# Rescheduling of the RWKV recurrence, attention and LoRA steps over the quarters on the tensor and vector engines, with the PSUM placement that goes with it

A Trainium2 kernel in raw Bass, reviewed for correctness before it was run.

## The reference

~~~python
import jax, jax.numpy as jnp
from jax import lax
import numpy as np
D_MODEL = 2048
BATCH = 1
SEQ = 1024
DEPTH = 1
D_MIX = D_MODEL
HEAD_DIM = 64
RWKV_WIDTH = D_MIX // 2
RWKV_HEADS = RWKV_WIDTH // HEAD_DIM
DECAY_LORA = 64
ICLR_LORA = 64
ATTN_WIDTH = D_MIX - RWKV_WIDTH
ATTN_Q_HEADS = ATTN_WIDTH // HEAD_DIM
GQA_GROUP = 8
ATTN_KV_HEADS = ATTN_Q_HEADS // GQA_GROUP
KV_WIDTH = ATTN_KV_HEADS * HEAD_DIM
WINDOW = 128
BLOCK = 128
RMS_EPS = 1e-5
LNX_EPS = 64e-5
NEG_INF = -1e30
RWKV_COLS = 4 * RWKV_WIDTH + DECAY_LORA + ICLR_LORA
ATTN_COLS = 2 * ATTN_WIDTH + 2 * KV_WIDTH
IN_COLS = RWKV_COLS + ATTN_COLS
kernel_name = "hymba_rwkv7_swa_sink_alibi_block"
def rmsnorm(x, gain):
    xf = x.astype(jnp.float32)
    y = xf * lax.rsqrt(jnp.mean(xf * xf, axis=-1, keepdims=True) + RMS_EPS)
    return (y * gain.astype(jnp.float32)).astype(x.dtype)
def token_shift_lerp(p, mu):
    prev = jnp.pad(p[:, :-1], ((0, 0), (1, 0), (0, 0)))
    return p + (prev - p) * mu
def rwkv7_scan(r, decay, k, v, kk, a):
    B, T, H, N = r.shape
    b = kk * a
    xs = tuple(jnp.swapaxes(t, 0, 1) for t in (r, decay, k, v, kk, b))
    def step(S, inp):
        r_t, w_t, k_t, v_t, kk_t, b_t = inp
        sa = -jnp.einsum('bhvk,bhk->bhv', S, kk_t)
        S = S * w_t[:, :, None, :] + sa[..., None] * b_t[:, :, None, :] + v_t[..., None] * k_t[:, :, None, :]
        y = jnp.einsum('bhvk,bhk->bhv', S, r_t)
        return S, y
    S0 = jnp.zeros((B, H, N, N), jnp.float32)
    _, ys = lax.scan(step, S0, xs)
    return jnp.swapaxes(ys, 0, 1)
def rwkv7_group(p, mu, w0, w_up, a0, a_up, k_k, k_a, r_k, lnx_gain, lnx_bias):
    B, T, _ = p.shape
    H, N = RWKV_HEADS, HEAD_DIM
    p = token_shift_lerp(p, mu)
    cuts = [RWKV_WIDTH, 2 * RWKV_WIDTH, 3 * RWKV_WIDTH, 3 * RWKV_WIDTH + DECAY_LORA,
            3 * RWKV_WIDTH + DECAY_LORA + ICLR_LORA]
    r, k, v, wd, ad, g = jnp.split(p, cuts, axis=-1)
    w_log = -jax.nn.softplus(-(w0 + jnp.tanh(wd) @ w_up)) - 0.5
    decay = jnp.exp(-jnp.exp(w_log))
    a = jax.nn.sigmoid(a0 + ad @ a_up)
    kk = (k * k_k).reshape(B, T, H, N)
    kk = kk / jnp.maximum(jnp.linalg.norm(kk, axis=-1, keepdims=True), 1e-12)
    k = k * (1.0 + (a - 1.0) * k_a)
    rh, kh, vh = (t.reshape(B, T, H, N) for t in (r, k, v))
    y = rwkv7_scan(rh, decay.reshape(B, T, H, N), kh, vh, kk, a.reshape(B, T, H, N))
    mean = jnp.mean(y, axis=-1, keepdims=True)
    var = jnp.mean(jnp.square(y - mean), axis=-1, keepdims=True)
    y = ((y - mean) * lax.rsqrt(var + LNX_EPS)).reshape(B, T, RWKV_WIDTH) * lnx_gain + lnx_bias
    bonus = jnp.sum(rh * kh * r_k, axis=-1, keepdims=True) * vh
    y = y + bonus.reshape(B, T, RWKV_WIDTH)
    return y * jax.nn.silu(g)
def alibi_slopes(n_heads):
    h = jnp.arange(1, n_heads + 1, dtype=jnp.float32)
    return jnp.exp2(-8.0 * h / n_heads)
def swa_sink_alibi_group(p, sinks):
    B, T, _ = p.shape
    nb = T // BLOCK
    cuts = [ATTN_WIDTH, ATTN_WIDTH + KV_WIDTH, ATTN_WIDTH + 2 * KV_WIDTH]
    q, k, v, g = jnp.split(p, cuts, axis=-1)
    qb = q.reshape(B, nb, BLOCK, ATTN_KV_HEADS, GQA_GROUP, HEAD_DIM)
    def band(t):
        tb = t.reshape(B, nb, BLOCK, ATTN_KV_HEADS, HEAD_DIM)
        prev = jnp.concatenate([jnp.zeros_like(tb[:, :1]), tb[:, :-1]], axis=1)
        return jnp.concatenate([prev, tb], axis=2)
    kw, vw = band(k), band(v)
    s = jnp.einsum('bnqhgd,bnkhd->bnhgqk', qb, kw) * (HEAD_DIM ** -0.5)
    qi = jnp.arange(BLOCK)[:, None]
    kj = jnp.arange(2 * BLOCK)[None, :]
    dist = BLOCK + qi - kj
    blk = jnp.arange(nb)[:, None, None]
    valid = (dist >= 0) & (dist < WINDOW) & ((blk - 1) * BLOCK + kj[None] >= 0)
    slopes = alibi_slopes(ATTN_Q_HEADS).reshape(ATTN_KV_HEADS, GQA_GROUP)
    s = s - slopes[:, :, None, None] * dist.astype(jnp.float32)
    s = jnp.where(valid[None, :, None, None], s, NEG_INF)
    sink = jnp.broadcast_to(sinks.reshape(ATTN_KV_HEADS, GQA_GROUP)[None, None, :, :, None, None],
                            s.shape[:-1] + (1,))
    prob = jax.nn.softmax(jnp.concatenate([s, sink], axis=-1), axis=-1)[..., :-1]
    o = jnp.einsum('bnhgqk,bnkhd->bnqhgd', prob, vw).reshape(B, T, ATTN_WIDTH)
    return o * jax.nn.silu(g)
def setup_inputs(seed: int = 0) -> dict:
    key = jax.random.key(seed)
    ks = jax.random.split(key, 20)
    f32 = jnp.float32
    L = DEPTH
    x = jax.random.normal(ks[0], (BATCH, SEQ, D_MODEL), f32)
    norm_gain = 1.0 + 0.05 * jax.random.normal(ks[1], (L, D_MODEL), f32)
    w_in = jax.random.normal(ks[2], (L, D_MODEL, IN_COLS), f32) * D_MODEL ** -0.5
    mu_rwkv = jax.random.uniform(ks[3], (L, RWKV_COLS), f32)
    w0 = jax.random.uniform(ks[4], (L, RWKV_WIDTH), f32, minval=-4.0, maxval=1.0)
    w_up = jax.random.normal(ks[5], (L, DECAY_LORA, RWKV_WIDTH), f32) * 0.5 * DECAY_LORA ** -0.5
    a0 = 0.5 * jax.random.normal(ks[6], (L, RWKV_WIDTH), f32)
    a_up = jax.random.normal(ks[7], (L, ICLR_LORA, RWKV_WIDTH), f32) * 0.5 * ICLR_LORA ** -0.5
    k_k = 0.85 + 0.05 * jax.random.normal(ks[8], (L, RWKV_WIDTH), f32)
    k_a = 1.0 + 0.05 * jax.random.normal(ks[9], (L, RWKV_WIDTH), f32)
    r_k = -0.04 + 0.02 * jax.random.normal(ks[10], (L, RWKV_HEADS, HEAD_DIM), f32)
    lnx_gain = 1.0 + 0.05 * jax.random.normal(ks[11], (L, RWKV_WIDTH), f32)
    lnx_bias = 0.01 * jax.random.normal(ks[12], (L, RWKV_WIDTH), f32)
    attn_sinks = 0.5 * jax.random.normal(ks[13], (L, ATTN_Q_HEADS), f32)
    w_out = jax.random.normal(ks[14], (L, D_MIX, D_MODEL), f32) * D_MIX ** -0.5
    final_gain = 1.0 + 0.05 * jax.random.normal(ks[15], (D_MODEL,), f32)
    return {"x": x, "norm_gain": norm_gain, "w_in": w_in, "mu_rwkv": mu_rwkv, "w0": w0,
            "w_up": w_up, "a0": a0, "a_up": a_up, "k_k": k_k, "k_a": k_a, "r_k": r_k,
            "lnx_gain": lnx_gain, "lnx_bias": lnx_bias, "attn_sinks": attn_sinks,
            "w_out": w_out, "final_gain": final_gain}
def reference(x, norm_gain, w_in, mu_rwkv, w0, w_up, a0, a_up, k_k, k_a, r_k,
              lnx_gain, lnx_bias, attn_sinks, w_out, final_gain):
    f32 = jnp.float32
    for l in range(DEPTH):
        h = rmsnorm(x, norm_gain[l])
        proj = (h @ w_in[l]).astype(f32)
        p_rwkv, p_attn = proj[..., :RWKV_COLS], proj[..., RWKV_COLS:]
        y_rwkv = rwkv7_group(p_rwkv, mu_rwkv[l].astype(f32), w0[l].astype(f32),
                             w_up[l].astype(f32), a0[l].astype(f32), a_up[l].astype(f32),
                             k_k[l].astype(f32), k_a[l].astype(f32), r_k[l].astype(f32),
                             lnx_gain[l].astype(f32), lnx_bias[l].astype(f32))
        y_attn = swa_sink_alibi_group(p_attn, attn_sinks[l].astype(f32))
        mix = jnp.concatenate([y_rwkv, y_attn], axis=-1).astype(x.dtype)
        x = x + mix @ w_out[l]
    return rmsnorm(x, final_gain)
_drawn_inputs = setup_inputs
def setup_inputs(seed=0):
    import zlib
    import numpy as np
    out = dict(_drawn_inputs(seed))
    spreads = {}
    factors = {'w_up': 4.345,
     'k_k': 32.098,
     'k_a': 3.496,
     'r_k': 4.218,
     'lnx_gain': 3.563,
     'lnx_bias': 26.272,
     'attn_sinks': 6.888}
    for name, (base, spread) in spreads.items():
        noise = np.random.default_rng([zlib.crc32(name.encode()), seed]).standard_normal(out[name].shape)
        drawn = base * np.exp(spread * noise) if base else spread * noise
        out[name] = __import__('jax').numpy.asarray(drawn.astype(out[name].dtype))
    for name, factor in factors.items():
        out[name] = (out[name] * factor).astype(out[name].dtype)
    return out
~~~

## The kernel before

This version passed the check below.

Parts that the change does not touch are left out, as marked.

~~~python
import math
from contextlib import ExitStack
import concourse.bass as bass
import numpy as np
from concourse import mybir
F32 = mybir.dt.float32
F32R = mybir.dt.float32r
U8 = mybir.dt.uint8
ALU = mybir.AluOpType
ACT = mybir.ActivationFunctionType
AX = mybir.AxisListType.X
P = 128
T = 1024
D = 2048
KC = D // P
HD = 64
PAIRS = 8
HEADS = 2 * PAIRS
LORA = 64
RW = PAIRS * P
AW = PAIRS * P
KVW = 2 * HD
RWKV_COLS = 4 * RW + 2 * LORA
TILES = (RWKV_COLS + 2 * AW + 2 * KVW) // P
C = 64
BT = 128
SUB = 16
HALF = T // 2
NB = HALF // BT
NCH = HALF // C
BH = 2 * NB
QK = KC // 4
DECAY = math.exp(-0.5)
RMS_EPS = 1e-5
LNX_EPS = 64e-5
PRE = 3
PER = 6
SPAN = 4 * PER
INTERVALS = 2 * PAIRS
# ... lines 40 to 42 left out
SEQS = OUT1 + KC
QUARTERS = 4 * SEQS
FIRST = (0, H1, OUT0, OUT1)
RAW, SPLIT, STAGE, SECOND = 3, 5, 5, 3
TAIL = 38
BLOCK_STEP = C * C + C
K_T, V_T, Q_T, GA_T, R_T, G_T = range(6)
PAR = ["mu_r", "mu_k", "mu_v", "mu_g", "w0", "a0", "k_k", "k_a", "r_k", "gain", "bias"]
NPAR = len(PAR)
CONSTS = {}
# ... lines 53 to 57 left out
CONST_COLS = _at
# ... lines 59 to 77 left out
def tile_of(i, t):
    return base(i) // 4 + t
def us_rows(c):
    return slice(C, 2 * C) if c == 0 else slice(0, C)
def vs_rows(c):
# ... lines 83 to 85 left out
TURNS = ((0, 0), (1, 1), (0, 1), (1, 0))
def many(ap, n):
    return ap.unsqueeze(1).broadcast_to([ap.shape[0], n, ap.shape[1]])
def program(nc, io, scr):
    with ExitStack() as ctx:
        def sb(name, shape, dt=F32):
            return ctx.enter_context(nc.sbuf_tensor(name, shape, dt))
        def sem(name):
            return ctx.enter_context(nc.semaphore(name))
# ... lines 95 to 170 left out
        psum = ctx.enter_context(nc.psum_tensor("psum", [P, 8, HALF], F32))
# ... lines 172 to 217 left out
        BY_POOL = 5
# ... lines 219 to 225 left out
        def diagonal(name):
            places = scr[name].rearrange("(p r) -> p r", r=BLOCK_STEP * SUB // C)[:, 0:SUB * C]
            return places.rearrange("p (s t) -> p s t", t=C)[:, :, 0:SUB]
        def current(gq):
            return [(j, gq - base(j)) for j in range(INTERVALS + 1) if 0 <= gq - base(j) < TAIL]
        def chunk_group(gq):
# ... lines 232 to 236 left out
        with nc.Block() as block:
            @block.sync
            def _(sp):
# ... lines 240 to 273 left out
                def recurrence(i, at):
# ... lines 275 to 280 left out
                    if at == 3:
                        sp.wait_ge(l_out, 2 * 16 * (i + 1))
                        sp.wait_ge(lev_full, 5 * i)
                        sp.dma_start(sub_l, diagonal("L")).then_inc(l_in, 16)
                    if at == 8:
# ... lines 286 to 300 left out
                    if at == 17:
                        sp.wait_ge(mixa_ready, 2 * i + 2)
                        sp.dma_start(scr["MIX"][PAIRS + n, :, cols], sa[:]).then_inc(mixa_stored, 16)
                    if at == 35:
                        sp.wait_ge(mix_ready, i + 1)
# ... lines 306 to 316 left out
                def store(h, t):
                    if h == 1 and t < BY_POOL:
                        sp.wait_ge(scaled_pool, t + 1)
                    else:
                        sp.wait_ge(scaled, KC * h + t + 1 - (BY_POOL if h else 0))
                    sp.dma_start(io["out"][t, :, h * HALF:(h + 1) * HALF], xn[h][t]).then_inc(out_stored, 16)
                sp.dma_start(par1[:], io["par1"]).then_inc(par1_landed, 16)
# ... lines 324 to 438 left out
            def _(act):
# ... lines 440 to 516 left out
                def recurrence(i, at):
# ... lines 518 to 554 left out
                    if at == 25:
                        act.wait_ge(y_centred, i + 1)
                        nc.scalar.activation(ysq[:], ym[:], ACT.Square).then_inc(y_squared, 1)
                    if at == 27:
                        act.wait_ge(y_var, i + 1)
# ... lines 560 to 610 left out
            def _(dve):
# ... lines 612 to 620 left out
                def slices(ph, group):
                    for c in range(4 * group, 4 * group + 4):
# ... lines 623 to 630 left out
                        ins.then_inc(x_ready, 1)
                def read_tile(s, dst, scale=None):
                    dve.wait_ge(w_used, 4 * s + 4)
                    if scale is None:
# ... lines 635 to 687 left out
                def channels(j, at):
# ... lines 689 to 720 left out
                    if at == 11:
# ... lines 722 to 724 left out
                        then(nc.vector.tensor_copy(grow.rearrange("p (m d) -> p m d", d=HD),
                                                   inv2[:].unsqueeze(2).broadcast_to([P, BH, HD])))
                        dve.sem_inc(inv_ready, 1)
                    if at == 13:
# ... lines 729 to 762 left out
                    if at == 37:
                        dve.wait_ge(gate_sig, j + 1)
                        then(nc.vector.tensor_tensor(g, g, sig, ALU.mult))
                        nc.vector.scalar_tensor_tensor(bs[:], r, p(n, "bias"), g, ALU.add, ALU.mult)
                        then(nc.vector.tensor_scalar(gs[:], g, p(n, "gain"), None, ALU.mult))
                def masked(i, half):
                    dve.wait_ge(a_full, 2 * i + half + 1)
                    for hh in range(2):
                        bank = (6, 4)[half] + hh
                        ins = nc.vector.tensor_tensor(
                            am[:, 2 * half:2 * half + 2, hh].rearrange("p b c x t -> p b (c x t)"),
                            psum[:, bank].rearrange("p (b t) -> p b t", b=2), many(const("amask"), 2), ALU.mult)
                    then(ins)
                    dve.sem_inc(a_read, 1)
                def softmax_scores(i, rnd):
# ... lines 778 to 781 left out
                    for hh in range(2):
                        slope = 2.0 ** (-8.0 * (2 * n + hh + 1) / HEADS)
                        for bb in range(2):
                            dist = const("dist0" if h == 0 and rnd == 0 and bb == 0 else "dist")
                            ins = nc.vector.scalar_tensor_tensor(
                                score[:, 2 * bb + hh], dist, -slope, psum[:, 6 + hh, bb * 2 * BT:(bb + 1) * 2 * BT],
                                ALU.mult, ALU.add)
                    then(ins)
                    dve.sem_inc(s_read, 1)
                def softmax_top(i, rnd):
                    n = i % PAIRS
                    then(nc.vector.tensor_reduce(top[:, 0], score[:], AX, ALU.max))
                    sink = many(neg_sinks[:, 2 * n:2 * n + 2], 2)
                    pairs = "p (b h) -> p b h"
# ... lines 796 to 801 left out
                def softmax_norm(i, rnd):
                    dve.wait_ge(p_ready, 2 * i + rnd + 1)
                    then(nc.vector.tensor_tensor(part[:], top[:, 2], top[:, 3], ALU.add))
                    then(nc.vector.reciprocal(part[:], part[:]))
                    for x in range(4):
                        ins = nc.vector.tensor_scalar(score[:, x], score[:, x], part[:, x:x + 1], None, ALU.mult)
                    then(ins)
                    dve.sem_inc(p_norm, 1)
                def attended(i, rnd):
                    dve.wait_ge(o_full, 2 * i + rnd + 1)
                    cols = slice(rnd * 2 * BT, (rnd + 1) * 2 * BT)
                    then(nc.vector.tensor_tensor(sa[:, cols], sa[:, cols], psum[:, 4, 0:2 * BT], ALU.mult))
                    dve.sem_inc(mixa_ready, 1)
                def level(i, lev):
                    dve.wait_ge(lev_full, 5 * i + lev + 1)
                    if lev == 0:
                        dve.wait_ge(mix_stored, 16 * i)
                    for x in range(2):
                        part_ = psum[:, (6, 6, 6, 4, 6)[lev] + x, 0:NB * C].rearrange("p (b t) -> p b t", b=NB)
                        if lev in (0, 3):
                            mask = const("m16" if lev == 0 else "m32")
                            ins = nc.vector.tensor_tensor(ym[:, NB * x:NB * (x + 1)], part_, many(mask, NB), ALU.mult)
                        elif lev == 2:
                            ins = nc.vector.tensor_tensor(x32[:, x::2], x16[:, x::2], part_, ALU.subtract)
                        else:
                            old = x16_t if lev == 1 else xt
                            rows = head_rows(x)
                            for c in range(2):
                                at = slice(NB * c, NB * (c + 1))
                                ins = nc.vector.tensor_tensor(xt[rows, at], old[rows, at], part_[us_rows(c)],
                                                              ALU.subtract)
                    then(ins)
                    dve.sem_inc(lev_read, 1)
                def transition(i):
                    dve.wait_ge(mg_full, i + 1)
                    dve.wait_ge(mt_zero, i + 1)
                    for c in range(2):
                        for hh in range(2):
                            rows = slice(hh * HD, (hh + 1) * HD)
                            ins = nc.vector.tensor_tensor(
                                mt[rows, c::2, rows], many(const("ident")[rows, rows], NB),
                                psum[rows, 4 + c, 0:NB * HD].rearrange("p (b t) -> p b t", b=NB), ALU.subtract)
                    then(ins)
                    dve.sem_inc(mt_ready, 1)
                    for c in range(2):
                        ins = nc.vector.tensor_tensor(
                            gt[:, :, c], qr[:, :, 3 * c],
                            psum[:, 4 + c, NB * HD:2 * NB * HD].rearrange("p (b t) -> p b t", b=NB), ALU.subtract)
                    then(ins)
                    dve.sem_inc(gt_ready, 1)
                def recurrence(i, at):
                    if at == 0:
                        masked(i, 0)
                    if at == 1:
                        masked(i, 1)
                    if at == 5:
                        softmax_scores(i, 0)
                    if at == 6:
                        softmax_top(i, 0)
                    if at == 8:
                        softmax_norm(i, 0)
                    if at == 9:
                        softmax_scores(i, 1)
                    if at == 10:
                        softmax_top(i, 1)
                    if at == 11:
                        attended(i, 0)
                    if at == 12:
                        softmax_norm(i, 1)
                        level(i, 0)
                    if at == 14:
                        level(i, 1)
                    if at == 15:
                        level(i, 2)
                        attended(i, 1)
                    if at == 16:
                        level(i, 3)
                    if at == 17:
                        level(i, 4)
                        then(nc.vector.tensor_copy(states[:, 0], state[:, i % PAIRS]))
                    if at == 18:
                        dve.wait_ge(u_full, 2 * i + 2)
                        for hh in range(2):
                            ins = nc.vector.tensor_copy(wr[:, hh::2],
                                                        psum[:, 6 + hh, 0:NB * C].rearrange("p (b d) -> p b d", b=NB))
                        then(ins)
                        dve.sem_inc(wr_read, 1)
                    if at == 19:
                        transition(i)
                    if at == 24:
                        dve.wait_ge(y_full, i + 1)
                        dve.wait_ge(h_read, i + 1)
                        for hh in range(2):
                            ins = nc.vector.tensor_tensor(
                                y[:, :, hh], psum[:, 4 + hh, 0:NB * HD].rearrange("p (b d) -> p b d", b=NB),
                                hs[:, :, hh], ALU.add)
                        then(ins)
                        dve.sem_inc(y_read, 1)
                    if at == 25:
                        spread = [P, BH, HD]
                        then(nc.vector.tensor_reduce(stat[:, 0], ym[:], AX, ALU.add))
                        then(nc.vector.tensor_scalar(stat[:, 0], stat[:, 0], -1.0 / HD, None, ALU.mult))
                        then(nc.vector.tensor_tensor(ym[:], ym[:], stat[:, 0].unsqueeze(2).broadcast_to(spread),
                                                     ALU.add))
                        dve.sem_inc(y_centred, 1)
                    if at == 26:
                        dve.wait_ge(y_squared, i + 1)
                        then(nc.vector.tensor_reduce(stat[:, 1], ysq[:], AX, ALU.add))
                        dve.sem_inc(y_var, 1)
                    if at == 27:
                        spread = [P, BH, HD]
                        dve.wait_ge(y_root, i + 1)
                        then(nc.vector.reciprocal(stat[:, 1], stat[:, 1]))
                        then(nc.vector.tensor_tensor(ym[:], ym[:], stat[:, 1].unsqueeze(2).broadcast_to(spread),
                                                     ALU.mult))
                        dve.sem_inc(y_norm, 1)
                    if at == 33:
                        dve.wait_ge(yt_full, i + 1)
                        mix = ym[:].rearrange("p m t -> p (m t)")
                        then(nc.vector.tensor_tensor(mix, psum[:, 2], gs[:], ALU.mult))
                        dve.sem_inc(yt_read, 1)
                        then(nc.vector.tensor_tensor(mix, mix, bs[:], ALU.add))
                        dve.sem_inc(mix_ready, 1)
                def add(u):
                    h, t = divmod(u, KC)
                    dve.wait_ge(w_used, 4 * (OUT0 + u) + 4)
                    dve.wait_ge(xin_landed[u % 2], 16 * (u // 2 + 1))
                    if u == KC:
                        dve.wait_ge(mix_stored, 16 * INTERVALS)
                    nc.vector.tensor_tensor(xn[h][t], psum[:, (OUT0 + u) % 2], x_in[u % 2], ALU.add
                                            ).then_inc(tile_read, 1)
                def invert(h):
# ... lines 934 to 946 left out
                dve.wait_ge(par1_landed, 16)
                for part_ in range(4):
                    low(part_)
                    slices(0, part_)
                dve.wait_ge(consts_landed, 16)
                dve.wait_ge(par_landed, 16)
                dve.wait_ge(sinks_landed, 16)
                then(nc.vector.tensor_scalar(neg_sinks[:], sinks[:], -1.0, None, ALU.mult))
                for gq in range(QUARTERS):
                    if gq + 4 < QUARTERS:
                        low(gq + 4)
                    cg = chunk_group(gq)
                    if cg:
                        slices(*cg)
                    for j, at in current(gq):
                        if j >= 1:
                            recurrence(j - 1, at)
                        if j < INTERVALS:
                            channels(j, at)
                    prepare(gq)
                    u = gq // 4 - OUT0 - 1
                    if u >= 0 and gq % 4 == 0:
                        add(u)
                    if gq == 4 * OUT1 + 7:
                        dve.wait_ge(fgain_landed, 16)
                        invert(0)
                    if 0 <= gq - 4 * OUT1 - 8 < KC:
                        scale(0, gq - 4 * OUT1 - 8)
                add(2 * KC - 1)
                invert(1)
                for t in range(BY_POOL, KC):
                    if t == BY_POOL:
                        dve.wait_ge(c_squared, 2 * KC)
                    scale(1, t)
            @block.tensor
            def _(pe):
                def turn(dst, src):
                    return nc.tensor.transpose(dst, src, const("ident"))
                def quarter(gq, between):
                    s, part_ = divmod(gq, 4)
                    if part_ == 0 and s >= 2:
                        pe.wait_ge(tile_read, s - 1)
                    pe.wait_ge(w_ready, gq + 1)
                    for kk in range(QK):
                        c = QK * part_ + kk
                        if s in FIRST:
                            pe.wait_ge(x_ready, 16 * FIRST.index(s) + c + 1)
                        if kk == 2:
                            between()
                        cols = slice(kk * P, (kk + 1) * P)
                        for wt, xx in ((w_hi, x_hi), (w_hi, x_lo), (w_lo, x_hi)):
                            mm = nc.tensor.matmul(psum[:, s % 2], wt[gq % SPLIT][:, cols], xx[:, c],
                                                  start=(c == 0 and wt is w_hi and xx is x_hi),
                                                  stop=(c == KC - 1 and wt is w_lo))
                        if kk == QK - 1:
                            mm.then_inc(w_used, 1)
                        if s == 0:
                            if c == 0:
                                pe.wait_ge(consts_landed, 16)
                            pe.wait_ge(x_squared, c + 1)
                            nc.tensor.matmul(psum[:, 2], const("mean"), sq[c % 2], start=(c == 0), stop=(c == KC - 1)
                                             ).then_inc(sq_used, 1)
                def channels(j, at):
                    if at == 2:
                        h = j // PAIRS
                        pe.wait_ge(up_landed[j % 2], 16 * (j // 2 + 1))
                        pe.wait_ge(lora_ready, 2 * h + 2)
                        pe.wait_ge(rooted, h + 1)
                        pe.wait_ge(inv_ready, j)
                        pe.wait_ge(bonus_read, j)
                        if j == PAIRS:
                            pe.wait_ge(yt_read, PAIRS - 1)
                        for x in range(2):
                            rows = slice(x * LORA, (x + 1) * LORA)
                            nc.tensor.matmul(psum[:, 2 + x], lora_up[j % 2][rows, :], lora[rows, :],
                                             start=True, stop=True).then_inc(lora_done, 1)
                    if at == 4 and j % PAIRS == 0:
                        h = j // PAIRS
                        pe.wait_ge(va_raw, h + 1)
# ... lines 1026 to 1029 left out
                    if at == 10:
# ... lines 1031 to 1034 left out
                        for b in range(NB):
                            mm = nc.tensor.matmul(psum[:, 2, 2 * b:2 * b + 2], s1[:, b * P:(b + 1) * P],
                                                  const("head_of"), start=True, stop=True)
                        mm.then_inc(norm_done, 1)
# ... lines 1039 to 1046 left out
                    if at == 24:
                        pe.wait_ge(rkr_ready, j + 1)
                        pe.wait_ge(kk_read, j + 1)
                        nc.tensor.matmul(psum[:, 3], const("same_head"), s1, start=True, stop=True
                                         ).then_inc(bonus_done, 1)
                def products(i, half):
                    if half == 0:
                        pe.wait_ge(rkr_ready, i + 1)
                        pe.wait_ge(h_read, i)
                        pe.wait_ge(state_new, NCH * i)
                    else:
                        pe.wait_ge(y_read, i)
                    for bb in range(2):
                        b = 2 * half + bb
                        for c in range(2):
                            for hh in range(2):
                                rows = slice(hh * HD, (hh + 1) * HD)
                                dst = psum[:, (6, 4)[half] + hh, (2 * bb + c) * P:(2 * bb + c + 1) * P]
                                mm = nc.tensor.matmul(
                                    dst.rearrange("p (x t) -> p x t", t=C),
                                    kb[rows, b, 2 * c:2 * c + 2].rearrange("p s t -> p (s t)"),
                                    qr[rows, b, c::2], start=True, stop=True)
                    mm.then_inc(a_full, 1)
                def turns(i):
# ... lines 1071 to 1081 left out
                    mm.then_inc(t_full, 1)
                    for m in range(BH):
                        c, b = divmod(m, NB)
                        for hh in range(2):
                            rows = head_rows(hh)
                            mm = nc.tensor.matmul(psum[rows, 4 + hh, m * C:(m + 1) * C], qr[rows, b, 2 - c],
                                                  const("ident")[rows, rows], start=True, stop=True,
                                                  skip_group_check=True)
                    mm.then_inc(t_full, 1)
                def scores(i, rnd):
                    h, n = divmod(i, PAIRS)
                    if rnd == 0:
                        pe.wait_ge(t_read, 4 * i + 2)
                    else:
                        pe.wait_ge(s_read, 2 * i + 1)
                    for bb in range(2):
                        b = 2 * rnd + bb
                        at = h * HALF + b * BT
                        for hh in range(2):
                            rows = slice(hh * HD, (hh + 1) * HD)
                            mm = nc.tensor.matmul(psum[:, 6 + hh, bb * 2 * BT:(bb + 1) * 2 * BT],
                                                  q[rows, b * BT:(b + 1) * BT], kw[rows, n // 4, at:at + 2 * BT],
                                                  start=True, stop=True)
                    mm.then_inc(s_full, 1)
                def turn_p(i, rnd):
                    pe.wait_ge(p_norm, 2 * i + rnd + 1)
                    if rnd == 0:
                        pe.wait_ge(z_read, i + 1)
                    else:
                        pe.wait_ge(mixa_ready, 2 * i + 1)
                    for x in range(4):
# ... lines 1113 to 1116 left out
                    mm.then_inc(pt_full, 1)
                def values(i, rnd):
                    h, n = divmod(i, PAIRS)
                    kv = slice((n // 4) * HD, (n // 4 + 1) * HD)
                    pe.wait_ge(pt_read, 2 * i + rnd + 1)
                    for bb in range(2):
                        for wnd in range(2):
                            for hh in range(2):
                                f = 2 * (2 * bb + hh) + wnd
                                mm = nc.tensor.matmul(psum[hh * HD:(hh + 1) * HD, 4, bb * BT:(bb + 1) * BT],
                                                      va[:, NB * h + 2 * rnd + bb + wnd, kv],
                                                      pt[:, f // 4, (f % 4) * P:(f % 4 + 1) * P],
                                                      start=(wnd == 0), stop=(wnd == 1), skip_group_check=True)
                    mm.then_inc(o_full, 1)
                def from_chunks(bank, lhs, rhs):
                    for b in range(NB):
                        for c, hh in TURNS:
                            mm = nc.tensor.matmul(psum[head_rows(hh), bank + c, b * C:(b + 1) * C], lhs(b, c, hh),
                                                  rhs(b, c, hh), start=True, stop=True, skip_group_check=True)
                    return mm
                def from_heads(bank, lhs, rhs):
                    for b in range(NB):
                        for c, hh in TURNS:
                            rows, m = head_rows(hh), NB * c + b
                            mm = nc.tensor.matmul(psum[us_rows(c), bank + hh, b * C:(b + 1) * C], lhs[rows, m],
                                                  rhs[rows, m], start=True, stop=True, skip_group_check=True)
                    return mm
                def masked_l(b, c, hh):
                    return am[us_rows(c), b, hh, c, 1 - c]
                def recurrence(i, at):
                    if at == 1:
                        products(i, 1)
                    if at == 3:
                        turns(i)
                    if at == 5:
                        scores(i, 0)
                    if at == 6:
                        pe.wait_ge(t_read, 4 * i + 4)
                        mm = from_chunks(4, lambda b, c, hh: am[vs_rows(c), b, hh, c, 1 - c],
                                         lambda b, c, hh: uv[vs_rows(c), c, b, hh])
                        mm.then_inc(z_full, 1)
                    if at == 9:
                        turn_p(i, 0)
                        scores(i, 1)
                    if at == 11:
                        values(i, 0)
                    if at == 12:
                        pe.wait_ge(s_read, 2 * i + 2)
                        pe.wait_ge(x_back, 4 * 16 * (i + 1))
                        from_chunks(6, masked_l, lambda b, c, hh: x16[us_rows(c), 2 * b + hh]).then_inc(lev_full, 1)
                    if at == 13:
                        turn_p(i, 1)
                    if at == 14:
                        pe.wait_ge(lev_read, 5 * i + 1)
                        from_heads(6, ym, x16_t).then_inc(lev_full, 1)
                    if at == 15:
                        values(i, 1)
                        pe.wait_ge(lev_read, 5 * i + 2)
                        from_heads(6, x16_t, ym).then_inc(lev_full, 1)
                    if at == 16:
                        pe.wait_ge(lev_read, 5 * i + 3)
                        pe.wait_ge(mixa_ready, 2 * i + 2)
                        from_chunks(4, masked_l, lambda b, c, hh: x32[us_rows(c), 2 * b + hh]).then_inc(lev_full, 1)
                    if at == 17:
                        pe.wait_ge(lev_read, 5 * i + 4)
                        from_heads(6, ym, xt).then_inc(lev_full, 1)
                    if at == 18:
                        pe.wait_ge(lev_read, 5 * i + 5)
                        from_heads(4, xt, zs).then_inc(u_full, 1)
                        from_heads(6, xt, kkt).then_inc(u_full, 1)
                    if at == 19:
                        pe.wait_ge(u_read, i + 1)
                        pe.wait_ge(wr_read, i + 1)
                        for b in range(NB):
                            for hh in range(2):
                                rows = slice(hh * HD, (hh + 1) * HD)
                                for c in range(2):
                                    us = us_rows(c)
                                    nc.tensor.matmul(psum[rows, 4 + c, b * HD:(b + 1) * HD], wr[us, 2 * b + hh],
                                                     kbt[us, b, c, rows], start=True, stop=True,
                                                     skip_group_check=True)
                                    mm = nc.tensor.matmul(
                                        psum[rows, 4 + c, (NB + b) * HD:(NB + b + 1) * HD], wr[us, 2 * b + hh],
                                        am[us, b, hh, c, c], start=True, stop=True, skip_group_check=True)
                        mm.then_inc(mg_full, 1)
                        for b in range(NB):
                            for c in range(2):
                                for hh in range(2):
                                    rows = slice(hh * HD, (hh + 1) * HD)
                                    mm = nc.tensor.matmul(psum[rows, 6, (2 * b + c) * HD:(2 * b + c + 1) * HD],
                                                          kbt[:, b, c, rows], uv[:, c, b, hh],
                                                          start=(b == 0 and c == 0), stop=False,
                                                          skip_group_check=True)
                        for b in range(NB):
                            for hh in range(2):
                                for c in range(2):
                                    mm = nc.tensor.matmul(psum[vs_rows(c), 7, (2 * b + hh) * HD:(2 * b + hh + 1) * HD],
                                                          am[:, b, hh, c, c], uv[:, c, b, hh],
                                                          start=True, stop=True, skip_group_check=True)
# ... lines 1216 to 1218 left out
                    if at == 24:
                        pe.wait_ge(gt_ready, i + 1)
                        for b in range(NB):
                            for c in range(2):
                                for hh in range(2):
                                    rows = slice(hh * HD, (hh + 1) * HD)
                                    mm = nc.tensor.matmul(psum[vs_rows(c), 4 + hh, b * HD:(b + 1) * HD],
                                                          gt[rows, b, c], states[rows, 2 * b + c],
                                                          start=True, stop=True, skip_group_check=True)
                        mm.then_inc(y_full, 1)
                    if at == 29:
                        pe.wait_ge(y_norm, i + 1)
                        if i != PAIRS - 2 and i < INTERVALS - 1:
                            pe.wait_ge(t_read, 4 * i + 7)
                        if i < INTERVALS - 2 and i != PAIRS - 2:
                            pe.wait_ge(sigma_w, i + 3)
                        for b in range(NB):
                            mm = turn(psum[:, 2, b * P:(b + 1) * P], ym[:, 2 * b:2 * b + 2].rearrange("p m d -> p (m d)"))
                        mm.then_inc(yt_full, 1)
                def chain(i, m):
                    if m == 0:
                        pe.wait_ge(mt_ready, i + 1)
                    else:
                        pe.wait_ge(state_new, NCH * i + m)
                    nc.tensor.matmul(psum[:, 6, m * HD:(m + 1) * HD], mt[:, m], states[:, m], start=False, stop=True,
                                     skip_group_check=True).then_inc(state_full, 1)
                for gq in range(QUARTERS):
                    for j, at in current(gq):
                        if j >= 1:
                            recurrence(j - 1, at)
                        if j < INTERVALS:
                            channels(j, at)
                    if gq == 31:
                        pe.wait_ge(sq_added, KC)
                        nc.tensor.matmul(psum[:, 4], const("mean"), sq_sum, start=True, stop=True).then_inc(ms_done, 1)
                    if gq == 4 * OUT1 + 4:
                        pe.wait_ge(c_summed, KC)
                        nc.tensor.matmul(psum[:, 2], const("mean"), c_acc[:], start=True, stop=True
                                         ).then_inc(mean_done, 1)
                    def between():
                        for j, at in current(gq):
                            if j >= 1 and 20 <= at < 24:
                                chain(j - 1, 2 * (at - 20))
                            if j >= 1 and at == 0:
                                products(j - 1, 0)
                    quarter(gq, between)
                pe.wait_ge(c_summed, 2 * KC)
                nc.tensor.matmul(psum[:, 2], const("mean"), c_acc[:], start=True, stop=True).then_inc(mean_done, 1)
SCRATCH = {
    "MIX": (KC, P, T),
    "L": (2 * BH * BLOCK_STEP,), "X": (2 * BH * BLOCK_STEP,), "XT": (2 * BH * BLOCK_STEP,),
}
def layout(inputs):
    a = {n: np.asarray(v) for n, v in inputs.items()}
    def tiles(w, starts):
        w = w.reshape(4, QK, P, -1)
        w = np.stack([w[..., s:s + P] for s in starts])
        return np.ascontiguousarray(w.transpose(0, 1, 3, 2, 4)).reshape(len(starts), 4, P, QK * P)
    def channels(v, n):
        return np.asarray(v).reshape(n, P).T
# ... lines 1279 to 1290 left out
    out = {
# ... lines 1292 to 1294 left out
        "par": par,
        "par1": np.concatenate([channels(a["norm_gain"][0], KC), mu[3 * RW:3 * RW + 2 * LORA, None]], axis=1),
        "final_gain": channels(a["final_gain"], KC),
        "sinks": np.broadcast_to(a["attn_sinks"][0], (P, HEADS)),
        "lora_up": lora_up,
        "consts": constants(),
    }
    return {n: np.ascontiguousarray(v) for n, v in out.items()}
def kernel(**inputs):
# ... lines 1304 to 1307 left out
    io = {name: nc.dram_tensor(f"in_{name}", arrays[f"in_{name}"].shape, F32, kind="ExternalInput").ap()
          for name in (n[3:] for n in arrays)}
    scr = {name: nc.dram_tensor(f"scratch_{name}", shape, F32).ap() for name, shape in SCRATCH.items()}
    io["out"] = nc.dram_tensor("out", (KC, P, T), F32, kind="ExternalOutput").ap()
    program(nc, io, scr)
    r = run_bass_kernel_spmd(nc, [arrays], core_ids=[0])
    return np.ascontiguousarray(np.asarray(r.results[0]["out"]).reshape(D, T).T)[None]
~~~

## The change

The change shortens the per-interval dependency chain by issuing several steps a quarter earlier and grouping them. Both score products and their maskings sit together at step 1, the LoRA products move up to step 1, centring follows the output sum at step 24, and the Z, level-0 and second attention-value products move one step forward. Levels 1 and 2 of the block inverse need only `ym` and `x16_t`. The tensor engine therefore issues them back to back, with level 2 in columns 256 to 511 of banks 6 and 7, and the vector engine drains both in one step.

~~~diff
--- before.py
+++ after.py
@@ -816,9 +816,10 @@
                     dve.wait_ge(lev_full, 5 * i + lev + 1)
                     if lev == 0:
                         dve.wait_ge(mix_stored, 16 * i)
                     for x in range(2):
-                        part_ = psum[:, (6, 6, 6, 4, 6)[lev] + x, 0:NB * C].rearrange("p (b t) -> p b t", b=NB)
+                        at = NB * C if lev == 2 else 0
+                        part_ = psum[:, (6, 6, 6, 4, 6)[lev] + x, at:at + NB * C].rearrange("p (b t) -> p b t", b=NB)
                         if lev in (0, 3):
                             mask = const("m16" if lev == 0 else "m32")
                             ins = nc.vector.tensor_tensor(ym[:, NB * x:NB * (x + 1)], part_, many(mask, NB), ALU.mult)
                         elif lev == 2:
@@ -848,13 +849,16 @@
                             gt[:, :, c], qr[:, :, 3 * c],
                             psum[:, 4 + c, NB * HD:2 * NB * HD].rearrange("p (b t) -> p b t", b=NB), ALU.subtract)
                     then(ins)
                     dve.sem_inc(gt_ready, 1)
+                def centre(i):
+                    spread = [P, BH, HD]
+                    then(nc.vector.tensor_reduce(stat[:, 0], ym[:], AX, ALU.add))
+                    then(nc.vector.tensor_scalar(stat[:, 0], stat[:, 0], -1.0 / HD, None, ALU.mult))
+                    then(nc.vector.tensor_tensor(ym[:], ym[:], stat[:, 0].unsqueeze(2).broadcast_to(spread),
+                                                 ALU.add))
+                    dve.sem_inc(y_centred, 1)
                 def recurrence(i, at):
-                    if at == 0:
-                        masked(i, 0)
-                    if at == 1:
-                        masked(i, 1)
                     if at == 5:
                         softmax_scores(i, 0)
                     if at == 6:
                         softmax_top(i, 0)
@@ -870,10 +874,10 @@
                         softmax_norm(i, 1)
                         level(i, 0)
                     if at == 14:
                         level(i, 1)
+                        level(i, 2)
                     if at == 15:
-                        level(i, 2)
                         attended(i, 1)
                     if at == 16:
                         level(i, 3)
                     if at == 17:
@@ -896,15 +900,8 @@
                                 y[:, :, hh], psum[:, 4 + hh, 0:NB * HD].rearrange("p (b d) -> p b d", b=NB),
                                 hs[:, :, hh], ALU.add)
                         then(ins)
                         dve.sem_inc(y_read, 1)
-                    if at == 25:
-                        spread = [P, BH, HD]
-                        then(nc.vector.tensor_reduce(stat[:, 0], ym[:], AX, ALU.add))
-                        then(nc.vector.tensor_scalar(stat[:, 0], stat[:, 0], -1.0 / HD, None, ALU.mult))
-                        then(nc.vector.tensor_tensor(ym[:], ym[:], stat[:, 0].unsqueeze(2).broadcast_to(spread),
-                                                     ALU.add))
-                        dve.sem_inc(y_centred, 1)
                     if at == 26:
                         dve.wait_ge(y_squared, i + 1)
                         then(nc.vector.tensor_reduce(stat[:, 1], ysq[:], AX, ALU.add))
                         dve.sem_inc(y_var, 1)
@@ -958,12 +955,19 @@
                     cg = chunk_group(gq)
                     if cg:
                         slices(*cg)
                     for j, at in current(gq):
+                        if j >= 1 and at == 1:
+                            masked(j - 1, 0)
+                            masked(j - 1, 1)
+                    for j, at in current(gq):
                         if j >= 1:
                             recurrence(j - 1, at)
                         if j < INTERVALS:
                             channels(j, at)
+                    for j, at in current(gq):
+                        if j >= 1 and at == 24:
+                            centre(j - 1)
                     prepare(gq)
                     u = gq // 4 - OUT0 - 1
                     if u >= 0 and gq % 4 == 0:
                         add(u)
@@ -1006,9 +1010,9 @@
                             pe.wait_ge(x_squared, c + 1)
                             nc.tensor.matmul(psum[:, 2], const("mean"), sq[c % 2], start=(c == 0), stop=(c == KC - 1)
                                              ).then_inc(sq_used, 1)
                 def channels(j, at):
-                    if at == 2:
+                    if at == 1:
                         h = j // PAIRS
                         pe.wait_ge(up_landed[j % 2], 16 * (j // 2 + 1))
                         pe.wait_ge(lora_ready, 2 * h + 2)
                         pe.wait_ge(rooted, h + 1)
@@ -1133,25 +1137,26 @@
                         for c, hh in TURNS:
                             mm = nc.tensor.matmul(psum[head_rows(hh), bank + c, b * C:(b + 1) * C], lhs(b, c, hh),
                                                   rhs(b, c, hh), start=True, stop=True, skip_group_check=True)
                     return mm
-                def from_heads(bank, lhs, rhs):
+                def from_heads(bank, lhs, rhs, first=0):
                     for b in range(NB):
                         for c, hh in TURNS:
                             rows, m = head_rows(hh), NB * c + b
-                            mm = nc.tensor.matmul(psum[us_rows(c), bank + hh, b * C:(b + 1) * C], lhs[rows, m],
+                            cols = slice(first + b * C, first + (b + 1) * C)
+                            mm = nc.tensor.matmul(psum[us_rows(c), bank + hh, cols], lhs[rows, m],
                                                   rhs[rows, m], start=True, stop=True, skip_group_check=True)
                     return mm
                 def masked_l(b, c, hh):
                     return am[us_rows(c), b, hh, c, 1 - c]
                 def recurrence(i, at):
                     if at == 1:
+                        products(i, 0)
                         products(i, 1)
                     if at == 3:
                         turns(i)
                     if at == 5:
                         scores(i, 0)
-                    if at == 6:
                         pe.wait_ge(t_read, 4 * i + 4)
                         mm = from_chunks(4, lambda b, c, hh: am[vs_rows(c), b, hh, c, 1 - c],
                                          lambda b, c, hh: uv[vs_rows(c), c, b, hh])
                         mm.then_inc(z_full, 1)
@@ -1159,21 +1164,18 @@
                         turn_p(i, 0)
                         scores(i, 1)
                     if at == 11:
                         values(i, 0)
-                    if at == 12:
                         pe.wait_ge(s_read, 2 * i + 2)
                         pe.wait_ge(x_back, 4 * 16 * (i + 1))
                         from_chunks(6, masked_l, lambda b, c, hh: x16[us_rows(c), 2 * b + hh]).then_inc(lev_full, 1)
                     if at == 13:
                         turn_p(i, 1)
                     if at == 14:
+                        values(i, 1)
                         pe.wait_ge(lev_read, 5 * i + 1)
                         from_heads(6, ym, x16_t).then_inc(lev_full, 1)
-                    if at == 15:
-                        values(i, 1)
-                        pe.wait_ge(lev_read, 5 * i + 2)
-                        from_heads(6, x16_t, ym).then_inc(lev_full, 1)
+                        from_heads(6, x16_t, ym, NB * C).then_inc(lev_full, 1)
                     if at == 16:
                         pe.wait_ge(lev_read, 5 * i + 3)
                         pe.wait_ge(mixa_ready, 2 * i + 2)
                         from_chunks(4, masked_l, lambda b, c, hh: x32[us_rows(c), 2 * b + hh]).then_inc(lev_full, 1)
@@ -1258,10 +1260,8 @@
                     def between():
                         for j, at in current(gq):
                             if j >= 1 and 20 <= at < 24:
                                 chain(j - 1, 2 * (at - 20))
-                            if j >= 1 and at == 0:
-                                products(j - 1, 0)
                     quarter(gq, between)
                 pe.wait_ge(c_summed, 2 * KC)
                 nc.tensor.matmul(psum[:, 2], const("mean"), c_acc[:], start=True, stop=True).then_inc(mean_done, 1)
 SCRATCH = {
~~~

## The check

The check is the build for the chip, then a run in the instruction-level simulator with its race detector on. The run must end, and the outputs must be finite and agree with the reference within bounds. The ways it can end:

A. it passes
B. a data race: two accesses to the same memory (SBUF, PSUM or DRAM) that nothing orders, a PSUM bank conflict among them
C. a semaphore race: a wait that different increments can meet, or an increment or clear that is not ordered with a wait and can change what the wait sees
D. deadlock or hang: instructions wait on each other for ever, whether the build finds the cycle, the simulator stops, or the run times out
E. NaN or inf turns up in an output or on the way
F. wrong values: finite, but they differ from the reference by more than the check allows
G. a read of memory that was never written or still holds another tile's data, or an access out of bounds
H. the build refuses the kernel: no space, an operand or instruction that the hardware rules do not allow, or a check of the builder such as low-precision accumulation
I. the chip stops the program with an error

## The review, before the run

**Levels 1 and 2, banks 6 and 7 (highest risk).** NB * C = 4 * 64 = 256. Level 1 fills columns 0:256 of banks 6 and 7, and `from_heads(6, x16_t, ym, NB * C)` fills 256:512 of the same two banks.
- The old `pe.wait_ge(lev_read, 5 * i + 2)` between the two products is gone. PE increments `lev_full` to 5i+2 on the last level-1 matmul and goes straight on to 16 more matmuls.
- DVE in `level(i, 1)` waits only for 5i+2 and then reads `psum[:, 6 + x, 0:256]`. Nothing orders those reads against the level-2 writes.
- The bytes are disjoint and the data are independent: level 2 reads `x16_t` and `ym`, not the `xt` that level 1 writes. The bank is not disjoint.
- The quadrants meet too. The first level-2 turn is (c=0, hh=0), which writes bank 6, rows 64:128. DVE's first level-1 instruction (x=0, c=0) reads bank 6, rows `us_rows(0)` = 64:128.
- The Trainium skill's page "PSUM — Partial Sum Buffer" says a TensorE write beside a VectorE read in one bank and 32-partition quadrant collides even at disjoint columns, and that nothing arbitrates. Splitting the columns is therefore no substitute for the wait.
- In the visible code before the change, PE and its readers were separated by bank or by a read semaphore. This is the first deliberate same-bank overlap.

**Level counts.** `lev_full` still gets five increments per interval and `lev_read` five. Level 3 waits for 5i+3 before it uses `x32`. PE's in-order increments cannot swap values. Safe.

**has_written.** `start=True` in the second half clears bits, not level-1 data, and nothing accumulates there. Safe.

**Products and masking.** `products(i, 0)` keeps its waits on `h_read` and `state_new` for banks 6 and 7. `products(i, 1)` keeps `y_read` for banks 4 and 5. `masked(i, 0)` reads 6 and 7 while PE writes 4 and 5, which are different banks. PE reaches both products before its LoRA wait in that quarter, so putting `masked` at the front of DVE's quarter closes no visible cycle. `am` is rewritten only after `a_full`, which follows the PE reads of the previous interval. Safe.

**Centring.** `y_read` comes at step 24 and `centre` follows in the same DVE stream with `then`. ACT still waits for `y_centred` at 25. `ym` has no other writer in between. Safe.

**values(i, 1) at 14.** `pt_read` protects banks 4 and 5. `turn_p(i, 1)` already waited for `mixa_ready` 2i+1. Level 3 still waits for 2i+2. Race-safe.

**Level 0 at 11.** It keeps `s_read` 2i+2 (DVE step 9) and `x_back`. The write of `ym` still waits for `mix_stored`. Safe against races.

**Z at 5.** It keeps `t_read` 4i+4 before overwriting banks 4 and 5. Safe against races.

**LoRA at 1.** Banks 2 and 3 remain guarded by `inv_ready`, `bonus_read` and, for j = 8, `yt_read`.

**Deadlock.** PE now waits one quarter earlier for `bonus_read`, `t_read` 4i+4, `x_back` and `pt_read`, whose producers lie mostly in parts left out. With SPLIT = 5 and `low(gq + 4)`, the weight split probably needs the previous quarter finished. A producer placed one quarter later than its consumer could then close a cycle. The previous spacing (PE 13 to 15 for the probabilities, 24 to 26 for the bonus) suggests the producers sit in the middle quarter, so each wait is likely met in the same quarter. This is not closed by a visible line.

**Shapes and numerics.** Columns 256:512 fit a 512-wide bank, `part_` still rearranges 256 columns into four blocks, and the arithmetic is unchanged.

**Least trust:** the back-to-back level-1 and level-2 products against DVE's level-1 read in banks 6 and 7.

Chances: A 20%, B 62%, C 1%, D 12%, E 1%, F 1%, G 1%, H 1%, I 1%.

Forecast: B

## The result

The version failed with a data race.

~~~text
PsumBankConflict: PSUM bank conflict (core 0): DVE READ(psum) and the earlier PE WRITE(psum) both use PSUM bank 6, partitions 64-95, and nothing orders them: the earlier instruction is PE instruction #787 and engine DVE is only synchronized with PE instructions through #774. Two engines may not access one 2048-byte PSUM bank within the same 32-partition quadrant at the same time, reads included and whether or not their bytes overlap (here partitions 64-127 on PE and 64-127 on DVE): the bank is one single-ported RAM per partition and the hardware does not arbitrate. On trn2 the NEFF runs to completion and NRT reports TRAINIUM_NC_ERROR_TYPE_PSUM_COLLISION (NRT_EXEC_COMPLETED_WITH_ERR, code 1004), a colliding read can return corrupted data and a colliding Activation or DVE write is mostly dropped; measured for every pairing of a PE write, an Activation read or write and a DVE read or write in one block, clean across quadrants and across banks. Order the two with a semaphore wait, or put them on different banks. (neuron-cc's scheduler fences such pairs, in a pass concourse does not run; Tile serializes the accesses to each PSUM bank.)
Prior Instruction I-12708 :  PE Matmult out=[dt.float32@psum_set+265664:[[4096, 64], [1, 64]]] in=[dt.float32@ym_set+192:[[512, 64], [1, 64]], dt.float32@x16_t_set+192:[[512, 64], [1, 64]]] start_tensor_calc=True stop_tensor_calc=True tile_size=(64, 64) tile_position=(0, 64) 
Current Instruction I-6827 : DVE TensorTensor wait:S[lev_full]>=2 out=[dt.float32@xt_set:[[512, 64], [1, 256]]] in=[dt.float32@x16_t_set:[[512, 64], [1, 256]], dt.float32@psum_set+265216:[[4096, 64], [1, 256]]] op=AluOpType.subtract 
~~~

## The repair

A later version passed the same check. Against the failing version:

~~~diff
--- before.py
+++ after.py
@@ -811,20 +811,19 @@
                     dve.wait_ge(o_full, 2 * i + rnd + 1)
                     cols = slice(rnd * 2 * BT, (rnd + 1) * 2 * BT)
                     then(nc.vector.tensor_tensor(sa[:, cols], sa[:, cols], psum[:, 4, 0:2 * BT], ALU.mult))
                     dve.sem_inc(mixa_ready, 1)
                 def level(i, lev):
                     dve.wait_ge(lev_full, 5 * i + lev + 1)
                     if lev == 0:
                         dve.wait_ge(mix_stored, 16 * i)
                     for x in range(2):
-                        at = NB * C if lev == 2 else 0
-                        part_ = psum[:, (6, 6, 6, 4, 6)[lev] + x, at:at + NB * C].rearrange("p (b t) -> p b t", b=NB)
+                        part_ = psum[:, (6, 6, 2, 4, 6)[lev] + x, 0:NB * C].rearrange("p (b t) -> p b t", b=NB)
                         if lev in (0, 3):
                             mask = const("m16" if lev == 0 else "m32")
                             ins = nc.vector.tensor_tensor(ym[:, NB * x:NB * (x + 1)], part_, many(mask, NB), ALU.mult)
                         elif lev == 2:
                             ins = nc.vector.tensor_tensor(x32[:, x::2], x16[:, x::2], part_, ALU.subtract)
                         else:
                             old = x16_t if lev == 1 else xt
                             rows = head_rows(x)
                             for c in range(2):
@@ -1132,24 +1131,23 @@
                                                       pt[:, f // 4, (f % 4) * P:(f % 4 + 1) * P],
                                                       start=(wnd == 0), stop=(wnd == 1), skip_group_check=True)
                     mm.then_inc(o_full, 1)
                 def from_chunks(bank, lhs, rhs):
                     for b in range(NB):
                         for c, hh in TURNS:
                             mm = nc.tensor.matmul(psum[head_rows(hh), bank + c, b * C:(b + 1) * C], lhs(b, c, hh),
                                                   rhs(b, c, hh), start=True, stop=True, skip_group_check=True)
                     return mm
-                def from_heads(bank, lhs, rhs, first=0):
+                def from_heads(bank, lhs, rhs):
                     for b in range(NB):
                         for c, hh in TURNS:
                             rows, m = head_rows(hh), NB * c + b
-                            cols = slice(first + b * C, first + (b + 1) * C)
-                            mm = nc.tensor.matmul(psum[us_rows(c), bank + hh, cols], lhs[rows, m],
+                            mm = nc.tensor.matmul(psum[us_rows(c), bank + hh, b * C:(b + 1) * C], lhs[rows, m],
                                                   rhs[rows, m], start=True, stop=True, skip_group_check=True)
                     return mm
                 def masked_l(b, c, hh):
                     return am[us_rows(c), b, hh, c, 1 - c]
                 def recurrence(i, at):
                     if at == 1:
                         products(i, 0)
                         products(i, 1)
                     if at == 3:
@@ -1168,19 +1166,21 @@
                         pe.wait_ge(s_read, 2 * i + 2)
                         pe.wait_ge(x_back, 4 * 16 * (i + 1))
                         from_chunks(6, masked_l, lambda b, c, hh: x16[us_rows(c), 2 * b + hh]).then_inc(lev_full, 1)
                     if at == 13:
                         turn_p(i, 1)
                     if at == 14:
                         values(i, 1)
                         pe.wait_ge(lev_read, 5 * i + 1)
                         from_heads(6, ym, x16_t).then_inc(lev_full, 1)
-                        from_heads(6, x16_t, ym, NB * C).then_inc(lev_full, 1)
+                        if i < INTERVALS - 1:
+                            pe.wait_ge(kk_read, i + 2)
+                        from_heads(2, x16_t, ym).then_inc(lev_full, 1)
                     if at == 16:
                         pe.wait_ge(lev_read, 5 * i + 3)
                         pe.wait_ge(mixa_ready, 2 * i + 2)
                         from_chunks(4, masked_l, lambda b, c, hh: x32[us_rows(c), 2 * b + hh]).then_inc(lev_full, 1)
                     if at == 17:
                         pe.wait_ge(lev_read, 5 * i + 4)
                         from_heads(6, ym, xt).then_inc(lev_full, 1)
                     if at == 18:
                         pe.wait_ge(lev_read, 5 * i + 5)
~~~

## Which parts matter

Each of these was run through the same check:

- only the part of the repair at lines 820 to 821 (from `at = NB * C if lev == 2 else 0`) of the failing version: failed with a data race, as before
- only the part of the repair at lines 1145 to 1146 (from `cols = slice(first + b * C, first + (b + 1) * C)`) of the failing version: failed with a data race, as before
- only the part of the repair at lines 1177 to 1177 (from `from_heads(6, x16_t, ym, NB * C).then_inc(lev_full, 1)`) of the failing version: gave wrong values ("output 0 (1, 1024, 2048): relative error 1.635e-01 (under 2e-2 is asked for); farthest at (0, 564, 1853): -2.754300117492676 for -1.3736751079559326")
- the repair without its part at lines 820 to 821 (from `at = NB * C if lev == 2 else 0`) of the failing version: gave wrong values ("output 0 (1, 1024, 2048): relative error 1.635e-01 (under 2e-2 is asked for); farthest at (0, 564, 1853): -2.754300117492676 for -1.3736751079559326")
- the repair without its part at lines 1141 to 1141 (from `def from_heads(bank, lhs, rhs, first=0):`) of the failing version: passed the check

## Why

**The fault.** At step 14 the tensor engine issues two products with no wait between them:

`from_heads(6, ym, x16_t).then_inc(lev_full, 1)`
`from_heads(6, x16_t, ym, NB * C).then_inc(lev_full, 1)`

Both write banks 6 and 7, level 1 in columns 0:256 and level 2 in columns 256:512. The change removed the step-15 wait `pe.wait_ge(lev_read, 5 * i + 2)`, which had held level 2 until the vector engine had drained level 1.

**The message in numbers.** The vector instruction waits for `lev_full` >= 2, which is 5 * 0 + 1 + 1. It is therefore `level(0, 1)`.
- A PSUM row is 8 * 512 = 4096 elements, so partition 64 starts at 262144.
- The read at 265216 is 3072 past that, which is bank 6, column 0, partitions 64-127. This is x = 0, c = 0, the first subtraction of level 1.
- The write at 265664 is 3520 past it, which is bank 6, column 448 = 256 + 3 * 64. Its operands `ym_set+192` and `x16_t_set+192` give m = 3. It is the level-2 matmul for b = 3, c = 0, hh = 0.

If #774 is the last level-1 matmul, the 16 level-2 matmuls are #775 to #790. The first turn of b = 3 is then 775 + 12 = #787, as reported. The wait covers PE only through #774, and #787 meets the read in one bank and one quadrant. The columns differ, but the rule goes by bank and quadrant.

**What removes it.** The part at line 1177 moves level 2 to `from_heads(2, x16_t, ym)`, banks 2 and 3. Alone this part, which holds the move and a new wait, ended in wrong values with no race reported, so it takes away the conflict. It is a cure: level 1 is read from banks 6 and 7 while level 2 goes elsewhere.

The part at lines 820 to 821 makes `level` read banks 2 and 3 for lev 2. Without it the error was 1.635e-01, in both runs that had the line 1177 part but not this one. The vector engine then still read columns 256:512 of banks 6 and 7. By the visible code these hold the bb = 1 results of `scores(i, 1)`, so `x32` was built from attention scores. That origin is read from the code; no run shows it. Alone, this part left the race, because PE was unchanged.

**What does not matter.** The repair without the signature part at line 1141 passed. The part at lines 1145 to 1146 alone left the race, since level 2 then lands in columns 0:256 of the same banks. With the new call and the old signature, `first` is 0 and the old column expression gives the same slice, so these two parts together are tidying. By the visible code the part at lines 1145 to 1146 cannot be left out alone, because the new signature no longer defines `first`. The repair without it was not run.

**The new wait.** `pe.wait_ge(kk_read, i + 2)` belongs to the line 1177 part and was never tested apart. Banks 2 and 3 also carry the channel steps of interval i + 1, such as the LoRA products and the norm product in bank 2. The wait appears to hold level 2 until those have been read. The guard `i < INTERVALS - 1` is there because `channels` runs only for j < INTERVALS, so nothing would follow for the last i. The need for the wait was not run.

**Alternative.** Putting `pe.wait_ge(lev_read, 5 * i + 2)` back between the two products, with the split columns kept, should also order the pair, at the price of the overlap. Not run.

**Not settled.** How long the two accesses would overlap in time is not shown. The other moves in the change are unaltered in the repaired version, which passed, so they did not cause this failure.

## On a chip

Probably, if the two accesses overlap in time. The Trainium skill's page on PSUM reports that a TensorE write beside a VectorE read in one bank and quadrant raises `PSUM_COLLISION` (status 1004) on trn2 even at disjoint columns, and that colliding reads mostly return wrong data, here the level-1 values going into `xt`. This rests on that page and the tool message; how far the accesses overlap in time was not run.

## The review in hindsight

The forecast and the cause were right. The deciding step was to notice that the wait on `lev_read` 5i+2 had gone, and then not to accept the split columns as a replacement: "The bytes are disjoint and the data are independent" followed by "The bank is not disjoint."

The review then worked out the partitions, rows 64:128 for both the first level-2 turn and the first level-1 read. That is the pair of row ranges in the message. It pointed to the first matmul of the level-2 product, while the tool named the b = 3 one, in the same bank and rows.

The deadlock doubt, given 12%, was left open because the producers lie in parts left out. The repaired version keeps those earlier waits and passed, which closes it.

## What to carry to other kernels

When a change removes a wait between a matmul group and the next one, check the PSUM bank and the 32-partition quadrants of both against every pending reader. Separate columns of one bank do not make a TensorE write and a VectorE read safe. When an output is moved to another bank to gain overlap, move the reader with it, since here the writer's move (with its new wait) without the reader's ended the race and gave wrong values. Also look for what the new bank already carries and which semaphore says it has been read.
